# A change to a kernel

A Trainium2 kernel in raw Bass. Each change is traced through the code before it is run; then its result is given, and at the end why.

## The inputs

From the reference program:

~~~python
D_MODEL = 1024
BATCH = 1
SEQ = 256
DEPTH = 2
N_MEM = 256
HEAD_DIM = 64
N_MEM_HEADS = 4
MEM_WIDTH = N_MEM_HEADS * HEAD_DIM
CONV_WIDTH = D_MODEL - MEM_WIDTH
CONV_K = 3
N_Q_HEADS = CONV_WIDTH // HEAD_DIM
N_KV_HEADS = 4
GROUP = N_Q_HEADS // N_KV_HEADS
Q_WIDTH = N_Q_HEADS * HEAD_DIM
KV_WIDTH = N_KV_HEADS * HEAD_DIM
A_PROJ = 3 * CONV_WIDTH + MEM_WIDTH
B_PROJ = Q_WIDTH + MEM_WIDTH
WINDOW = 128
BLOCK = 128
REL_BUCKETS = 32
REL_MAX_DIST = 128
D_FF = ((8 * D_MODEL + 3 * 256 - 1) // (3 * 256)) * 256
N_A = DEPTH // 2
N_B = DEPTH - N_A
EPS = 1e-5
N_MIXERS = 2
N_ML_LAYERS = (DEPTH + 1) // 2
N_NSA_LAYERS = DEPTH // 2
RMS_EPS = 1e-6
LN_EPS = 1e-6
NEG_INF = -1e30
ML_INNER = 2 * D_MODEL
ML_HEADS = 4
ML_DH = ML_INNER // ML_HEADS
ML_CONV = 4
ML_QKV_BLK = 4
ML_NBLK = ML_INNER // ML_QKV_BLK
ML_CHUNK = 64
NSA_HEADS = 16
NSA_GROUPS = 4
NSA_HPG = NSA_HEADS // NSA_GROUPS
NSA_DK = 64
NSA_DV = 64
NSA_INNER = NSA_HEADS * NSA_DV
ROPE_DIM = NSA_DK // 4
def setup_inputs(seed=0):
    out = dict(first_inputs(seed))
    for name, value in second_inputs(seed + 1).items():
        if name != "x":
            out[name + "_2"] = value
    return out
def setup_inputs(seed=0):
    import zlib
    import numpy as np
    out = dict(_drawn_inputs(seed))
    spreads = {}
    factors = {'kv_norm': 3.934,
     'b_sinks': 6.75,
     'mem_norm': 7.967,
     'ml_conv_b_2': 3.077,
     'ml_ln_w_2': 5.395,
     'ml_skip_2': 8.0,
     'nsa_norm_2': 8.0,
     'nsa_b_gate_2': 8.0,
     'nsa_cmp_pe_2': 4.659,
     'final_norm_2': 2.957}
    for name, (base, spread) in spreads.items():
        noise = np.random.default_rng([zlib.crc32(name.encode()), seed]).standard_normal(out[name].shape)
        drawn = base * np.exp(spread * noise) if base else spread * noise
        out[name] = __import__('jax').numpy.asarray(drawn.astype(out[name].dtype))
    for name, factor in factors.items():
        out[name] = (out[name] * factor).astype(out[name].dtype)
    return out
~~~

## The kernel

This version passes the check below. Parts that the changes do not touch are left out, as marked.

~~~python
from contextlib import ExitStack
import numpy as np
import concourse.bass as bass
from concourse import mybir
F32 = mybir.dt.float32
F32R = mybir.dt.float32r
ALU = mybir.AluOpType
ACT = mybir.ActivationFunctionType
AX_X = mybir.AxisListType.X
P = 128
T = 256
D = 1024
KC = D // P
HD = 64
# ... lines 15 to 19 left out
NEG = -1e30
# ... lines 21 to 24 left out
NCMP = 15
# ... lines 26 to 31 left out
for _name, _n in (("mem_norm", 8), ("mix0", 8), ("ffn0", 8), ("kv", 8), ("mix1", 8), ("ffn1", 8), ("final1", 8),
                  ("ml", 8), ("nsa", 8), ("final2", 8), ("aconv", 18), ("mlconv", 64), ("mlconvb", 16), ("lnw", 16),
                  ("skip", 16), ("sinks", 12), ("bif", 1), ("bgate", 48), ("pe", 64), ("cmpmask", 30), ("cmpany", 2)):
# ... lines 35 to 39 left out
        self.u, self.n, self.bank, self.free = u, n, bank, free
# ... lines 41 to 50 left out
        bank = banks[len(out) % len(banks)] if isinstance(banks, list) else banks(e)
# ... lines 52 to 87 left out
def _ml_bank(e):
    kind, c = e
    if kind == "x":
# ... lines 91 to 102 left out
PAIRS = [("mem", 0, c) for c in range(2)] + [("swa", 0, c) for c in range(6)] + [("mem", 1, c) for c in range(2)]
# ... lines 104 to 122 left out
def swa_head(c, h):
    return 6 * (c // 3) + c % 3 + 3 * h
def pair_banks(t):
    return (0, 2) if t < PAIRS_A[1] else (2 * (t % 2), 2 * (t % 2) + 1)
# ... lines 127 to 129 left out
def build(nc, xT, x_d, memT, mem_d, stream, cols_d, ident_d, causal_d, bias_d, swamask_d, rope_d, sel_d, bd_d, mlw_d,
          gsel_d, gatew_d, w1_d, w2_d, rows_d, out):
    with ExitStack() as ctx:
        def sem(name):
            return ctx.enter_context(nc.semaphore(name))
# ... lines 135 to 137 left out
        def region(nbytes):
            at = top[0]
            top[0] += (nbytes + 31) // 32 * 32
            assert top[0] <= room, (top[0], room)
            return at
        def place(name, at, shape, dt=F32):
            return nc.alloc_sbuf_tensor_at(name, shape, dt, offset=base + at)
        def own(name, shape, dt=F32):
            n = int(np.prod(shape[1:])) * 4
            return place(name, region(n), shape, dt)
        raw = own("raw", [P, RAW, 1024])
        wh = own("wh", [P, RING, 1024], F32R)
        wl = own("wl", [P, RING, 1024], F32R)
        x = own("x", [P, 2, D])
        hxa_at = region(16384)
        hxa = place("hxa", hxa_at, [P, KC, 2, T], F32R)
        xsq_at = region(8192)
        xjunk = place("xjunk", xsq_at, [P, D])
        xo = place("xo", hxa_at, [P, D])
        grow2 = place("grow2", xsq_at + 4096, [P, D])
        gw8 = place("gw8", xsq_at + 4096, [P, 2, ML_CH, 32])
        R = own("R", [P, T])
        rm_at = region(T * 4)
        Rm = place("Rm", rm_at, [P, T])
        partner = place("partner", rm_at, [P, T])
        std_at = region(T * 4)
# ... lines 164 to 172 stand in the diff
        warm = eps[:, 3:4]
        gain2 = own("gain2", [P, KC])
        mcol = own("mcol", [P, 8])
        mssq, mstd, mrt = mcol[:, 0:2], mcol[:, 2:4], mcol[:, 4:6]
        ssq = own("ssq", [P, 8, 2])
        std2 = own("std2", [P, 8, 2])
        rt2 = own("rt2", [P, 8, 2])
        rml = own("rml", [P, 2])
        ms = own("ms", [P, 2])
        diag = own("diag", [P, 2, P])
        nmax = own("nmax", [P, 2, 6])
        sums = own("sums", [P, 3, 6])
        coef = own("coef", [P, 3, 6])
        esink = own("esink", [P, 2, 4])
        gates = own("gates", [P, 2, 48])
        gcol = own("gcol", [P, 2, 4])
        vmean = own("vmean", [P, 2])
        gwh = own("gwh", [P, KC, 48], F32R)
        gwl = own("gwl", [P, KC, 48], F32R)
        A = region(16384)
        B = region(16384)
        C = region(17792)
        Dr = region(16384)
        E = region(16384)
        F = region(12 * 384 * 4)
# ... lines 198 to 200 left out
        mem = place("mem", Dr + 8192, [P, KC, T])
# ... lines 202 to 219 left out
        nsinks = place("nsinks", E + 13376, [P, 12])
        biasm = place("biasm", F, [P, 12, 384])
        swamask = place("swamask", Dr + 4096, [P, 384])
# ... lines 223 to 261 left out
        blocks64 = place("blocks64", F, [P, 32 * 4 * NCMP + 4])
        blk = blocks64[:, 0:32 * 4 * NCMP].rearrange("p (v t g c) -> p v t g c", v=2, t=16, g=4)
# ... lines 264 to 274 left out
        h1 = place("h1", E + 11264, [P, 2, 4 * NCMP])
        n_y = place("n_y", E + 11776, [P, T])
        n_e = place("n_e", E + 12800, [P, 2, T])
        kcmp = place("kcmp", E + 14848, [P, 2, NCMP])
        vx = place("vx", E + 8192, [P, 2, 2, 2, HD])
        cs = place("cs", E + 14976, [P, 2, 4, NCMP])
# ... lines 281 to 285 left out
        ps = ctx.enter_context(nc.psum_tensor("ps", [P, 8, 512], F32))
        def col(name, i=0, n=1, rows=slice(0, P)):
            if name == "final1*ml":
                return gain2[:, i:i + 1]
            a = COLS[name][0] + i
            return cols[rows, a:a + n]
        landed = [sem(f"landed{i}") for i in range(RAW)]
        xT_landed = [sem(f"xT_landed{i}") for i in range(2)]
        x_landed, grow1_landed, grow2_landed = sem("x_landed"), sem("grow1_landed"), sem("grow2_landed")
        mem_landed, cols_landed, ident_landed, consts_landed, bias_landed, bd_landed, mlw_landed, w1_landed = (
            sem(n) for n in ("mem_landed", "cols_landed", "ident_landed", "consts_landed", "bias_landed", "bd_landed",
                             "mlw_landed", "w1_landed"))
        wh_ready, wl_ready, unit_done, proj_taken = (
            sem(n) for n in ("wh_ready", "wl_ready", "unit_done", "proj_taken"))
        consts_set, gain2_ready, gw_ready, bias_ready = (
            sem(n) for n in ("consts_set", "gain2_ready", "gw_ready", "bias_ready"))
        x_ready, memx_landed, mssq_ready, mstd_ready, mrt_ready, norms_landed, first_landed, half_hi, half_lo = (
            sem(n) for n in ("x_ready", "memx_landed", "mssq_ready", "mstd_ready", "mrt_ready", "norms_landed",
                             "first_landed", "half_hi", "half_lo"))
        x_turned, ssq_ready, std2_ready, rt2_ready, diag_ready, rrow_made, rrow_ready, x1_ready, out_ready, half_ready, xo_made, last_ready = (
            sem(n) for n in ("x_turned", "ssq_ready", "std2_ready", "rt2_ready", "diag_ready", "rrow_made",
                             "rrow_ready", "x1_ready", "out_ready", "half_ready", "xo_made", "last_ready"))
        xg_ready, ms_ready = sem("xg_ready"), sem("ms_ready")
        hi_ready, lo_ready = sem("hi_ready"), sem("lo_ready")
        swamask_landed = sem("swamask_landed")
        silu_ready, prod_ready, yhi_ready, y_ready, acc_done = (
            sem(n) for n in ("silu_ready", "prod_ready", "yhi_ready", "y_ready", "acc_done"))
        gu_done, h_ready, h_turned = (sem(n) for n in ("gu_done", "h_ready", "h_turned"))
        scores_ready, rowmax_ready, exp_ready, probs_ready, nsinks_ready = (
            sem(n) for n in ("scores_ready", "rowmax_ready", "exp_ready", "probs_ready", "nsinks_ready"))
        turned, pT_copied, pair_out = (sem(n) for n in ("turned", "pT_copied", "pair_out"))
        conv_ready, xconv_ready, qk_ready, qk_copied, v_done, vmean_ready, skip_ready, mbd_ready, gw8_ready, gw8_zeroed = (
            sem(n) for n in ("conv_ready", "xconv_ready", "qk_ready", "qk_copied", "v_done", "vmean_ready",
                             "skip_ready", "mbd_ready", "gw8_ready", "gw8_zeroed"))
        gsel_landed = sem("gsel_landed")
        gq_copied = sem("gq_copied")
        gsum_ready, g_negabs, g_ln, g_ready, g_m, g_em_ready, g_turned, gcol_ready = (
            sem(n) for n in ("gsum_ready", "g_negabs", "g_ln", "g_ready", "g_m", "g_em_ready", "g_turned",
                             "gcol_ready"))
        ml_scored, ml_rows_made, ml_rows_copied, ml_log_decayed, ml_decayed, ml_masked, ml_weighed, v_centred = (
            sem(n) for n in ("ml_scored", "ml_rows_made", "ml_rows_copied", "ml_log_decayed", "ml_decayed",
                             "ml_masked", "ml_weighed", "v_centred"))
        ml_summed, ml_den_ready, ml_squared, ml_parted, ml_part_copied, ml_sq_summed, ml_var_ready, ml_std_ready, ml_normed, ml_done = (
            sem(n) for n in ("ml_summed", "ml_den_ready", "ml_squared", "ml_parted", "ml_part_copied", "ml_sq_summed", "ml_var_ready",
                             "ml_std_ready", "ml_normed", "ml_done"))
        partners_zeroed, k_partners, q_partner, q_cos, q_sin, q_roped = (
            sem(n) for n in ("partners_zeroed", "k_partners", "q_partner", "q_cos", "q_sin", "q_roped"))
        n_scored, n_max, n_cmax, n_exp, n_cexp, n_coef, n_sel, n_win, n_cmp, n_turned, n_copied, n_out, n_zeroed = (
            sem(n) for n in ("n_scored", "n_max", "n_cmax", "n_exp", "n_cexp", "n_coef", "n_sel", "n_win", "n_cmp",
                             "n_turned", "n_copied", "n_out", "n_zeroed"))
        glog_done, glog_copied, glog_turned, glog_ready, gexp_ready = (
# ... lines 337 to 343 stand in the diff
        def z_of(c):
            if c < 2:
                return zpre[:, c, :]
            return zlo[:, c, :] if c < 8 else zhi[:, c - 8, :]
        NEEDS = {}
        for c in range(2):
            NEEDS["mem", 0, c] = PA["K", 0, 1].n + 1
            NEEDS["mem", 1, c] = PB["q", 6 + c].n + 1
        for c in range(6):
            NEEDS["swa", 0, c] = PB["q", c].n + 1
        for c in range(8):
            NEEDS["nsa", c] = PN["q", c].n + 1
        class Chain:
            def __init__(self, eng, s):
                self.eng, self.sem, self.n = eng, s, 0
            def __call__(self, ins):
                ins.then_inc(self.sem, 1)
                self.n += 1
                self.eng.wait_ge(self.sem, self.n)
        block = ctx.enter_context(nc.Block())
        @block.sync
        def _(sp):
# ... lines 366 to 380 left out
            sp.dma_start(mem[:], memT).then_inc(mem_landed, 16)
# ... lines 382 to 415 left out
        def _(pe):
# ... lines 417 to 490 left out
            def rrow(row, bank):
                pe.wait_ge(diag_ready, row + 1)
                for t in range(2):
                    mm = pe.matmul(ps[:, bank, t * P:t * P + P], ones[:], diag[:, t, :], start=True, stop=True)
# ... lines 495 to 535 left out
            def scores(t):
                kind, layer, c = PAIRS[t]
                if t >= 1:
                    pe.wait_ge(exp_ready, t if t < PAIRS_A[1] else t - 1)
                pe.wait_ge(proj_taken, NEEDS[kind, layer, c])
                banks = pair_banks(t)
                for st in range(2):
                    for h in range(2):
                        rows = slice(HD * h, HD * h + HD)
                        if kind == "mem":
# ... lines 546 to 553 left out
            def turn(t):
                kind, layer, c = PAIRS[t]
# ... lines 556 to 558 left out
                for h in range(2):
                    pr = prob[:, t % 2, 512 * h:512 * h + 512]
                    if kind == "mem":
# ... lines 562 to 569 left out
            def values(t):
                kind, layer, c = PAIRS[t]
# ... lines 572 to 574 left out
                if kind == "mem" and layer == 0:
                    pe.wait_ge(proj_taken, PA["V", 0].n + 1)
                for step in range(2):
                    for h in range(2):
                        rows = slice(HD * h, HD * h + HD)
                        pt = pT[:, t % 2, h, :]
                        if kind == "mem":
                            head = slice((2 * c + h) * HD, (2 * c + h) * HD + HD)
                            mm = pe.matmul(ps[rows, 6, 0:T], mv[:, layer, step, head], pt[:, step * T:step * T + T],
# ... lines 584 to 816 left out
            def compress():
                pe.wait_ge(w1_landed, 16)
                pe.wait_ge(blk_ready, 4)
                for t in range(16):
                    for kv in range(2):
                        at = (16 * kv + t) * 4 * NCMP
# ... lines 823 to 825 left out
            def compress_out(kv):
# ... lines 827 to 829 left out
                for g in range(4):
                    h1g = h1[:, kv, g * NCMP:g * NCMP + NCMP]
                    if kv == 0:
                        rows = slice(HD * (g % 2), HD * (g % 2) + HD)
                        mm = pe.matmul(ps[rows, 4, g // 2 * NCMP:g // 2 * NCMP + NCMP], w2[:, 0, :], h1g,
                                       start=True, stop=True)
                    else:
                        for st in range(2):
                            r0 = 2 * HD // 2 * (g % 2) + 32 * st
                            mm = pe.matmul(ps[r0:r0 + NCMP, 4, HD + g // 2 * HD:2 * HD + g // 2 * HD], h1g, w2[:, 1, :],
# ... lines 840 to 873 left out
            def n_scores(p):
# ... lines 875 to 883 left out
                for st in range(2):
# ... lines 885 to 891 left out
                    for h in range(2):
                        rows = slice(HD * h, HD * h + HD)
                        mm = pe.matmul(ps[:, 2 * h, 384 + NCMP * st:384 + NCMP * st + NCMP], nq[rows, p, tok],
# ... lines 895 to 993 left out
        def _(act):
# ... lines 995 to 1012 left out
            def high_pair(src, hx, gain, p):
                for k in (2 * p, 2 * p + 1):
                    act.activation(hx[:, k, 0, :], src[:, k, :], ACT.Copy, scale=col(gain, k)).then_inc(hi_ready, 1)
            def square(q, t, junk=xjunk, src=x):
                act.activation(junk[:], src[:, t, :], ACT.Square, accum_out=ssq[:, q, t:t + 1]).then_inc(ssq_ready, 1)
# ... lines 1018 to 1024 left out
            def root2(q, e):
                act.activation(std2[:, q, :], ssq[:, q, :], ACT.Sqrt, bias=eps[:, e:e + 1], scale=1.0 / D)\
                    .then_inc(std2_ready, 1)
            def highs(hx, gain, stage, turned, banks, before=None):
                for k in range(KC):
# ... lines 1030 to 1035 left out
                    act.activation(hx[:, k, 0, :], ps[:, banks[b], h * T:h * T + T], ACT.Copy,
                                   scale=col(gain, k)).then_inc(hi_ready, 1)
            def attend(a, b, plan, fills, out_plan):
                n = b - a
                done = 0
                for i in range(max(n + 3, len(fills) + 1)):
                    f = fills[i] if i < len(fills) else []
                    cs = [e for e in fills[i - 1] if e[0] == "c"] if 1 <= i <= len(fills) else []
                    if cs:
                        for e in f[:1]:
                            ahead_of(plan[e], e)
                        for e in cs:
# ... lines 1048 to 1050 left out
                    if not cs:
# ... lines 1052 to 1084 left out
                pair_high(a + 6)
                copy_turned(a + 7)
                ahead(PB_OUT["out", 1])
                pair_high(a + 7)
                for k in range(2, KC):
                    ahead(PB_OUT["out", k])
            def exps(t):
                kind, layer, c = PAIRS[t]
                act.wait_ge(rowmax_ready, t + 1)
                if t >= 2:
                    act.wait_ge(turned, t - 1)
                b = t % 2
                banks = pair_banks(t)
                for h in range(2):
                    for st in range(2):
# ... lines 1100 to 1106 stand in the diff
                e.then_inc(exp_ready, 1)
            def copy_turned(t):
                act.wait_ge(turned, t + 1)
                if t >= 2:
                    act.wait_ge(pair_out, t - 1)
                n = 2 * T if PAIRS[t][0] == "mem" else 384
                act.activation(pT[:, t % 2, :, 0:n], ps[:, 4:6, 0:n], ACT.Copy).then_inc(pT_copied, 1)
            def pair_high(t):
                kind, layer, c = PAIRS[t]
                act.wait_ge(pair_out, t + 1)
                act.activation(y[:, c + (6 if kind == "mem" else 0), 0, :], ps[:, 6, 0:T], ACT.Copy)\
                    .then_inc(yhi_ready, 1)
            def high(src, slot, m):
                act.wait_ge(prod_ready, m + 1)
                act.activation(y[:, slot, 0, :], src, ACT.Copy).then_inc(yhi_ready, 1)
            def ffn(plan, f, q, s0, y0, rnd, gain):
# ... lines 1123 to 1131 left out
                def group(g, i=None):
# ... lines 1133 to 1136 left out
                    for t in range(2):
# ... lines 1138 to 1141 left out
                        act.activation(f_s[:, t, :], ps[:, bank + t, 0:T], ACT.Silu, scale=rt2[:, q, t:t + 1])\
# ... lines 1143 to 1194 left out
            for j, e in enumerate(A_PRE):
# ... lines 1196 to 1199 left out
                if 1 <= j <= 4:
                    high_pair(mem, hxm, "mem_norm", j - 1)
                if j and A_PRE[j - 1][0] == "c":
                    high(t_y[:], A_PRE[j - 1][1], A_PRE[j - 1][1])
                if j == 6:
                    act.wait_ge(memx_landed, 16)
                    for t in range(2):
                        act.activation(memx[:, t, :], memx[:, t, :], ACT.Square, accum_out=mssq[:, t:t + 1])\
                            .then_inc(mssq_ready, 1)
                    act.wait_ge(mssq_ready, 2)
                    act.activation(mstd, mssq, ACT.Sqrt, bias=eps[:, 0:1], scale=1.0 / D).then_inc(mstd_ready, 1)
# ... lines 1211 to 1222 left out
            act.activation(warm, eps[:, 0:1], ACT.Exp)
# ... lines 1224 to 1231 left out
            for c in range(ML_CH + 3):
                if c < ML_CH:
                    if c == 0:
# ... lines 1235 to 1238 left out
                        for t in range(2):
                            e = act.activation(std2[:, Q_ML, t:t + 1], ssq[:, Q_ML, t:t + 1], ACT.Sqrt,
                                               bias=eps[:, 1:2], scale=ms[:, t:t + 1])
# ... lines 1242 to 1250 left out
                if 1 <= c <= ML_CH:
                    act.wait_ge(conv_ready, c)
                    act.activation(xconv[:, c - 1, :], cacc[:], ACT.Silu, bias=col("mlconvb", c - 1))\
                        .then_inc(xconv_ready, 1)
                if c == 1:
# ... lines 1256 to 1258 left out
                    for t in range(2):
                        act.activation(x[:, t, :], xg[:, t, :], ACT.Copy, scale=rt2[:, Q_FINAL1, t:t + 1])\
                            .then_inc(x1_ready, 1)
                if c >= 3:
# ... lines 1263 to 1265 left out
                    if b % 4 == 3:
                        act.wait_ge(v_done, b + 1)
                        for st in range(2):
                            act.activation(mvt[:, st, 512 * (b // 4):512 * (b // 4) + 512], ps[:, (2, 7)[st], :],
                                           ACT.Copy, scale=-1.0 / 512, accum_out=vmean[:, st:st + 1])\
                                .then_inc(vmean_ready, 1)
                    act.activation(skipx[:, b, :], xconv[:, b, :], ACT.Copy, scale=col("skip", b))\
# ... lines 1273 to 1279 left out
            link(act.activation(g_e[:], g_n[:], ACT.Exp))
            act.activation(g_e[:], g_e[:], ACT.Ln, bias=eps[0:4, 2:3]).then_inc(g_ln, 1)
            act.wait_ge(g_m, 1)
            act.activation(g_em[32:36, :], g_n[:], ACT.Exp, scale=-1.0).then_inc(g_em_ready, 1)
            ahead(PM["z", 2].u)
            ahead(PM["z", 3].u)
            def decays(h):
# ... lines 1287 to 1289 left out
                act.activation(h_w[:, h % 2, 0:384], h_w[:, h % 2, 0:384], ACT.Exp).then_inc(ml_decayed, 1)
# ... lines 1291 to 1300 left out
            for h in range(ML_HEADS):
# ... lines 1302 to 1329 left out
                act.activation(h_t[:], h_t[:], ACT.Sqrt, bias=eps[:, 1:2]).then_inc(ml_std_ready, 1)
# ... lines 1331 to 1339 left out
            for j, e in enumerate(N_PRE):
                if j == 11:
                    act.wait_ge(h1_sum, 1)
                    act.activation(h1t[:], ps[:, 1, 0:P], ACT.Silu).then_inc(h1_silu, 1)
                ahead_of(PN[e], e)
                if j == 9:
                    act.wait_ge(glog_done, 1)
                    act.activation(glog[:], ps[0:48, 4, T:2 * T], ACT.Copy).then_inc(glog_copied, 1)
                if j == 11:
                    act.wait_ge(glog_ready, 1)
                    act.activation(gates[:], gates[:], ACT.Exp, scale=-1.0).then_inc(gexp_ready, 1)
            def n_exps(t):
                act.wait_ge(n_max, t + 1)
                if t >= 3:
                    act.wait_ge(n_turned, t - 2)
                for st in range(2):
# ... lines 1356 to 1362 stand in the diff
            def n_window(t):
                act.wait_ge(n_coef, t + 1)
                for st in range(2):
                    pr = nprob[:, t % 3, 384 + st * P:512 + 2 * st * P]
                    e = act.activation(pr, pr, ACT.Copy, scale=coef[:, t % 3, 2 + st:3 + st])
                e.then_inc(n_win, 1)
            def n_copy(t):
                act.wait_ge(n_turned, t + 1)
                if t >= 2:
                    act.wait_ge(n_out, t // 2)
                if t % 2 == 0:
                    act.activation(npT[:, 0, 0:512], ps[:, 4, 0:512], ACT.Copy)
                    e = act.activation(npT[:, 0, 512:896], ps[:, 5, 0:384], ACT.Copy)
                else:
                    e = act.activation(npT[:, 1, :].rearrange("p (b c) -> p b c", b=2)[:, :, 0:384],
# ... lines 1378 to 1382 left out
            for p in range(N_PAIRS):
# ... lines 1384 to 1392 left out
                act.activation(cs[:, p % 2, :, :], cs[:, p % 2, :, :], ACT.Exp).then_inc(n_cexp, 1)
# ... lines 1394 to 1398 left out
                if p == 0:
                    act.wait_ge(cmp_sum, 2)
                    act.wait_ge(n_zeroed, 1)
                    for g in range(2):
                        for st in range(2):
                            r = slice(HD * g + 32 * st, HD * g + 32 * st + NCMP)
# ... lines 1405 to 1417 left out
                for e in N_FILL[p]:
                    if e[0] == "z":
                        act.wait_ge(proj_taken, PN[e].n + 1)
                        act.activation(n_e[:, e[1] % 2, :], zs[:, e[1], :], ACT.Tanh, scale=0.5).then_inc(z_tanh, 1)
# ... lines 1422 to 1432 left out
            act.activation(std2[:, Q_FINAL2, 0:1], ssq[:, Q_FINAL2, 0:1], ACT.Sqrt, bias=eps[:, 1:2],
                           scale=1.0 / D).then_inc(std2_ready, 1)
            for half, dst in enumerate((ms[:, 0:1], ssq[:, Q_FINAL2, 1:2])):
                o = slice(512 * half, 512 * half + 512)
                act.wait_ge(x_ready, 4 * 5 + 3 + half)
                act.activation(xjunk[:, o], x[:, 1, o], ACT.Square, accum_out=dst).then_inc(ssq_ready, 1)
            act.wait_ge(ssq_ready, 2 * Q_FINAL2 + 3)
            act.wait_ge(half_ready, 1)
            act.activation(std2[:, Q_FINAL2, 1:2], ssq[:, Q_FINAL2, 1:2], ACT.Sqrt, bias=ms[:, 1:2],
                           scale=1.0 / D).then_inc(std2_ready, 1)
            act.wait_ge(rt2_ready, Q_FINAL2 + 2)
            act.wait_ge(xo_made, 2)
            act.activation(xo[:, 640:D], xo[:, 640:D], ACT.Copy, scale=rt2[:, Q_FINAL2, 1:2]).then_inc(last_ready, 1)
# ... lines 1446 to 1448 left out
        def _(dve):
            link = Chain(dve, dve_chain)
# ... lines 1451 to 1457 left out
            def lows(src, hx, gain, stage, k0=0, k1=KC):
                for k in range(k0, k1):
                    dve.wait_ge(hi_ready, 8 * stage + k + 1)
                    dve.scalar_tensor_tensor(out=hx[:, k, 1, :], in0=src[:, k, :], scalar=col(gain, k),
                                             in1=hx[:, k, 0, :].bitcast(F32), op0=ALU.mult, op1=ALU.subtract)\
                        .then_inc(lo_ready, 1)
            def lows_turned(hx, gain, stage, banks):
                for k in range(KC):
                    b, h = TURN_AT[k]
                    dve.wait_ge(hi_ready, 8 * stage + (1, 3, 3, 4, 6, 6, 8, 8)[k])
                    dve.scalar_tensor_tensor(out=hx[:, k, 1, :], in0=ps[:, banks[b], h * T:h * T + T],
                                             scalar=col(gain, k), in1=hx[:, k, 0, :].bitcast(F32), op0=ALU.mult,
# ... lines 1470 to 1474 left out
            def diagonal(r):
                for t in range(2):
                    e = dve.tensor_scalar(diag[:, t, :], ident[:], r[:, t:t + 1], None, ALU.mult)
# ... lines 1478 to 1482 left out
            def take_from(u, bank, dst, r, scale=None):
                dve.wait_ge(unit_done, u + 1)
                src = ps[:, bank, 0:T]
                if scale is None:
                    dve.tensor_tensor(dst, src, r[:], ALU.mult).then_inc(proj_taken, 1)
                else:
                    dve.scalar_tensor_tensor(out=dst, in0=src, scalar=scale, in1=r[:], op0=ALU.mult,
# ... lines 1490 to 1494 left out
            def take(c, dst, r, scale=None):
                take_from(c.u, c.bank, dst, r, scale)
# ... lines 1497 to 1502 left out
            def residual(rnd, u_last, order=BY_HALF):
                for p, (t, half) in enumerate(order):
# ... lines 1505 to 1509 left out
                    dve.tensor_tensor(x[:, t, o], x[:, t, o], ps[:, 2 * t + half, :], ALU.add).then_inc(x_ready, 1)
# ... lines 1511 to 1529 left out
                    for e in fills[i] if i < len(fills) else []:
                        ahead_of(plan[e], e)
                        take_fill(e)
                    if i >= max(n, len(fills)):
                        ahead(out_plan["out", done])
                        done += 1
                for k in range(done, KC - 1):
                    ahead(out_plan["out", k])
            def maxima(t):
                kind, layer, c = PAIRS[t]
                nm = nmax[:, t % 2, 0:4]
                dve.wait_ge(scores_ready, t + 1)
                if kind == "mem":
                    for h in range(2):
                        sa = ps[:, pair_banks(t)[h], :].rearrange("p (s m) -> p s m", s=2)
# ... lines 1545 to 1558 stand in the diff
                if PAIRS[t][0] == "swa":
                    link(dve.tensor_tensor(sums[:, b, 0:4], sums[:, b, 0:4], esink[:, b, :], ALU.add))
                link(dve.reciprocal(coef[:, b, 0:4], sums[:, b, 0:4]))
                for h in range(2):
                    for st in range(2):
                        o = slice(st * T, st * T + T) if PAIRS[t][0] == "mem" else slice(st * P, st * P + P + st * P)
                        pr = prob[:, b, 512 * h + o.start:512 * h + o.stop]
                        e = dve.tensor_scalar(pr, pr, coef[:, b, 2 * h + st:2 * h + st + 1], None, ALU.mult)
                e.then_inc(probs_ready, 1)
            def pair_low(t):
                kind, layer, c = PAIRS[t]
                low_part(ps[:, 6, 0:T], c + (6 if kind == "mem" else 0), Y_OF_PAIR[t])
            def ffn(plan, f, q, s0, y0, rnd, u_last, gain, stage, between, later=None):
                u0 = plan["gu", 0, 0]
                def ahead_at(u, i):
# ... lines 1574 to 1631 left out
            dve.tensor_tensor(gain2[:], col("final1", 0, KC), col("ml", 0, KC), ALU.mult).then_inc(gain2_ready, 1)
# ... lines 1633 to 1635 left out
            def take_a(e):
# ... lines 1637 to 1641 left out
                elif e[0] == "qm":
                    take(c, qm[:, e[1], :], R, scale=SCALE)
# ... lines 1644 to 1650 left out
                link(dve.tensor_scalar(t_y[:], cu[:, 0:T], col("aconv", j), None, ALU.mult))
                for tap in (1, 2):
                    link(dve.scalar_tensor_tensor(out=t_y[:], in0=cu[:, tap:tap + T],
                                                  scalar=col("aconv", 6 * tap + j), in1=t_y[:], op0=ALU.mult,
                                                  op1=ALU.add))
# ... lines 1656 to 1658 left out
            for j, e in enumerate(A_PRE):
# ... lines 1660 to 1679 left out
                if 1 <= j <= 4:
                    lows(mem, hxm, "mem_norm", 1, 2 * j - 2, 2 * j)
# ... lines 1682 to 1702 left out
            dve.tensor_scalar(nsinks[:], col("sinks", 0, 12), -1.0, None, ALU.mult).then_inc(nsinks_ready, 1)
# ... lines 1704 to 1706 left out
            def take_q(c):
                take(PB["q", c], qm[:, c, :], R, scale=SCALE)
# ... lines 1709 to 1743 left out
            def score_weights():
                dve.wait_ge(mlw_landed, 16)
                link(dve.tensor_tensor(wkr, wkr, bdc[:, 0:ML_CH, :].unsqueeze(2).to_broadcast([P, ML_CH, 4, 4]), ALU.mult))
                link(dve.tensor_reduce(m4[:], wkr, AX_X, ALU.add))
                dve.tensor_tensor(mbd[:].rearrange("p c (b s) -> p c b s", s=4),
                                  blkmask.unsqueeze(1).to_broadcast([P, ML_CH, 32, 4]),
                                  m4[:].unsqueeze(2).to_broadcast([P, ML_CH, 32, 4]), ALU.mult).then_inc(mbd_ready, 1)
            def gate_sum_weights():
                link(dve.tensor_tensor(wifr, wifr, bdc.unsqueeze(2).to_broadcast([P, 3 * ML_CH, 8, 4]), ALU.mult))
                link(dve.tensor_reduce(g8[:], wifr, AX_X, ALU.add))
                dve.wait_ge(gw8_zeroed, 1)
                dve.tensor_tensor(gw8[:, 0, :, 0:8], g8[:, 0:ML_CH, :], g8[:, ML_CH:2 * ML_CH, :], ALU.add)
# ... lines 1756 to 1765 left out
            def centre(h):
                for st in range(2):
                    dve.wait_ge(vmean_ready, 2 * h + st + 1)
                    v = mvt[:, st, 512 * h:512 * h + 512]
                    e = dve.tensor_scalar(v, ps[:, (2, 7)[st], :], vmean[:, st:st + 1], None, ALU.add)
# ... lines 1771 to 1773 left out
            for c in range(ML_CH + 4):
                if c < ML_CH:
# ... lines 1776 to 1801 left out
                    link(dve.tensor_scalar(cacc[:], xp[:, 0:T], col("mlconv", c), None, ALU.mult))
                    for tap in (1, 2, 3):
                        e = dve.scalar_tensor_tensor(out=cacc[:], in0=xp[:, tap:tap + T],
                                                     scalar=col("mlconv", ML_CH * tap + c), in1=cacc[:],
                                                     op0=ALU.mult, op1=ALU.add)
# ... lines 1807 to 1820 left out
            dve.tensor_scalar(g_i[:], ps[0:4, 3, 0:T], col("bif", rows=slice(0, 4)), None, ALU.add)
            link(dve.tensor_scalar(g_f[:], ps[32:36, 3, 0:T], col("bif", rows=slice(32, 36)), None, ALU.add))
# ... lines 1823 to 1828 left out
            link(dve.tensor_tensor_scan(g_F[:], g_f[:], g_n[:], 0.0, ALU.mult, ALU.add))
# ... lines 1830 to 1832 left out
            link(dve.tensor_tensor(g_n[:], g_F[:], g_M[:], ALU.add))
# ... lines 1834 to 1837 left out
            def decays(h):
                dve.wait_ge(ml_rows_made, h + 1)
                w = h_w[:, h % 2, :]
                dve.tensor_scalar(w[:, 0:T], ps[:, 2, 0:T], gcol[:, 0, h:h + 1], 0.0, ALU.add, ALU.min)
                dve.tensor_scalar(w[:, T:T + P], ps[:, 2, P:T], gcol[:, 1, h:h + 1], 0.0, ALU.add, ALU.min)\
# ... lines 1843 to 1865 left out
            def add_skip(h):
# ... lines 1867 to 1869 left out
                dve.tensor_tensor(xc, xc, h_sq[:], ALU.add).then_inc(ml_done, 1)
# ... lines 1871 to 1883 left out
            for h in range(ML_HEADS):
# ... lines 1885 to 1928 left out
                for c in range(4):
                    if h == ML_HEADS - 1 and c == 2:
                        gated(9, 11)
                    e = dve.scalar_tensor_tensor(out=h_sq[:, c, :], in0=ps[:, 6 + c // 2, c % 2 * T:c % 2 * T + T],
                                                 scalar=col("lnw", 4 * h + c), in1=h_a[:], op0=ALU.mult,
# ... lines 1934 to 1947 left out
            def rotate():
                dve.wait_ge(k_partners, 16 * 4 * 5)
                p4 = nqr[:, 3:7, :]
                dve.tensor_tensor(p4, p4, rope[:, 1, :].unsqueeze(1).to_broadcast([P, 4, T]), ALU.mult)
                link(dve.tensor_tensor(kk[:], kk[:], rope[:, 0, :].unsqueeze(1).to_broadcast([P, 4, T]), ALU.mult))
                dve.tensor_tensor(kk[:], kk[:], p4, ALU.add).then_inc(q_roped, 4)
                dve.tensor_tensor(nqr[:, 7, :], nqr[:, 7, :], rope[:, 1, :], ALU.mult)
                link(dve.tensor_tensor(nqr[:, 0, :], nq[:, 0, :], rope[:, 0, :], ALU.mult))
                dve.tensor_tensor(nqr[:, 0, :], nqr[:, 0, :], nqr[:, 7, :], ALU.add).then_inc(q_roped, 1)
            for j, e in enumerate(N_PRE):
# ... lines 1958 to 1967 left out
                if j == 11:
                    dve.wait_ge(gexp_ready, 1)
                    link(dve.tensor_scalar(gates[:], gates[:], 1.0, None, ALU.add))
                    link(dve.reciprocal(gates[:], gates[:]))
                    for st in range(2):
                        g0 = gates[:, st, :].rearrange("p (h r) -> p r h", r=3)[:, 0, :]
                        b = dve.tensor_scalar(g0, g0, col("cmpany", st), None, ALU.mult)
                    link(b)
                    dve.wait_ge(cmp_sum, 1)
                    dve.tensor_copy(kcmp[:].rearrange("p k c -> p (k c)"), ps[:, 4, 0:2 * NCMP])\
# ... lines 1978 to 1982 left out
                elif e[0] == "q":
                    take(c, nq[:, e[1], :], R, scale=SCALE)
                elif j:
                    take(c, {"kc": kraw, "vc": vraw, "ks": ks, "kw": kw}[e[0]][:, e[1], :], R)
                if j == 9:
                    dve.wait_ge(glog_turned, 1)
                    for st in range(2):
                        b = dve.scalar_tensor_tensor(out=gates[:, st, :], in0=ps[:, 4, 64 + 48 * st:112 + 48 * st],
                                                     scalar=rt2[:, Q_NSA, st:st + 1], in1=col("bgate", 0, 48),
                                                     op0=ALU.mult, op1=ALU.add)
                    b.then_inc(glog_ready, 1)
                if j == 10:
                    dve.wait_ge(h1_turned, 1)
                    dve.tensor_copy(h1[:], ps[:, 2, 0:P].rearrange("p (v c) -> p v c", v=2)[:, :, 0:4 * NCMP])\
                        .then_inc(h1_ready, 1)
            def take_n(e):
                if e[0] == "q":
                    take(PN[e], nq[:, e[1], :], R, scale=SCALE)
                else:
# ... lines 2002 to 2020 stand in the diff
            def n_cmp_probs(p):
                dve.wait_ge(n_cexp, p + 1)
                h = nsa_head(2 * p)
                c4 = cs[:, p % 2, :, :]
                link(dve.tensor_reduce(csum[:, p % 2, :], c4, AX_X, ALU.add))
                link(dve.reciprocal(ccoef[:, p % 2, :], csum[:, p % 2, :]))
                cf = ccoef[:, p % 2, :].rearrange("p (h s) -> p h s", h=2)
                link(dve.tensor_tensor(cf, cf, gates[:, :, 3 * h:3 * h + 13:12].rearrange("p s h -> p h s"), ALU.mult))
                if p == 0:
                    dve.wait_ge(n_zeroed, 1)
                if p >= 2:
                    dve.wait_ge(n_turned, 2 * p - 3)
                dve.tensor_tensor(pc[:, p % 2, :].rearrange("p (x k) -> p x k", k=32)[:, :, 0:NCMP], c4,
                                  ccoef[:, p % 2, :].unsqueeze(2).to_broadcast([P, 4, NCMP]), ALU.mult)\
                    .then_inc(n_cmp, 1)
            def n_probs(t):
# ... lines 2037 to 2041 left out
                link(dve.reciprocal(cf, sums[:, t % 3, 0:4]))
# ... lines 2043 to 2050 left out
            def n_gate(c):
                dve.wait_ge(z_tanh, c + 1)
                dve.scalar_tensor_tensor(out=zs[:, c, :], in0=n_e[:, c % 2, :], scalar=1.0, in1=zs[:, c, :], op0=ALU.add,
                                         op1=ALU.mult).then_inc(z_silu, 1)
                dve.wait_ge(z_silu, c + 1)
# ... lines 2056 to 2108 left out
            def add(p):
# ... lines 2110 to 2115 left out
                dve.tensor_tensor(x[:, t, o], x[:, t, o], ps[:, 2 * t + half, :], ALU.add).then_inc(x_ready, 1)
# ... lines 2117 to 2120 left out
            add(0)
            add(1)
# ... lines 2123 to 2127 left out
            for half in range(2):
                o = slice(512 * half, 512 * half + 512)
                add(2 + half)
                dve.wait_ge(x_ready, 4 * 5 + 3 + half)
                dve.tensor_tensor(xo[:, o], x[:, 1, o], grow2[:, o], ALU.mult).then_inc(xo_made, 1)
                if half == 0:
                    dve.wait_ge(ssq_ready, 2 * Q_FINAL2 + 2)
                    dve.tensor_scalar(ms[:, 1:2], ms[:, 0:1], 1.0 / D, EPS2, ALU.mult, ALU.add).then_inc(half_ready, 1)
# ... lines 2136 to 2139 left out
        def _(pool):
            pool.wait_ge(unit_done, PF0["gu", 0, 0])
            for dst, src in ((causal[:], causal_d), (rope[:], rope_d), (sel4[:], sel_d),
# ... lines 2143 to 2145 left out
            pool.dma_start(swamask[:], swamask_d).then_inc(swamask_landed, 16)
            pool.wait_ge(swamask_landed, 16)
            for h in range(12):
                pool.wait_ge(unit_done, PF0["gu", 0, 0] + 8 + 4 * h)
                pool.dma_start(biasm[:, h, :], bias_d[:, h, :]).then_inc(bias_landed, 16)
                pool.wait_ge(bias_landed, 16 * (h + 1))
                nc.gpsimd.tensor_tensor(biasm[:, h, :], biasm[:, h, :], swamask[:], ALU.add).then_inc(bias_ready, 1)
# ... lines 2153 to 2159 left out
            def skip(h):
# ... lines 2161 to 2163 left out
                nc.gpsimd.tensor_tensor(xc, xc, h_sq[:], ALU.add).then_inc(ml_done, 1)
# ... lines 2165 to 2175 left out
            def blocks(kv, kc):
                view = (kraw, vraw)[kv][:, kc, :].rearrange("p (b a q) -> p a b q", a=8, q=2)
                for par in range(2):
                    rows = slice(HD * par, HD * par + HD)
                    pos = col("pe", 32 * kv, 32, rows).rearrange("p (a q) -> p a q", q=2)
                    for q in range(2):
                        for th in range(2):
                            e = nc.gpsimd.tensor_tensor(
                                blk[HD * q:HD * q + HD, kv, 8 * th:8 * th + 8, 2 * kc + par, :],
                                view[rows, :, th:th + NCMP, q],
                                pos[:, 8 * th:8 * th + 8, q].unsqueeze(2).to_broadcast([HD, 8, NCMP]), ALU.add)
# ... lines 2187 to 2190 left out
            nc.gpsimd.memset(blocks64[:, 32 * 4 * NCMP:32 * 4 * NCMP + 4], 0.0).then_inc(partners_zeroed, 1)
# ... lines 2192 to 2199 left out
            for c in range(1, N_PAIRS):
# ... lines 2201 to 2207 left out
                nc.gpsimd.tensor_tensor(nqr[:, c, :], nqr[:, c, :], partner[:], ALU.add).then_inc(q_roped, 1)
def stream_units(a):
# ... lines 2210 to 2218 left out
    def ffn(i):
        g, u, d = a["w_gate"][i], a["w_up"][i], a["w_down"][i]
        def group(n):
            c = slice(2 * P * n, 2 * P * n + 2 * P)
            gu = np.concatenate([g[:, c], u[:, c]], 1)
# ... lines 2224 to 2230 left out
    def head_cols(heads):
        return np.concatenate([np.arange(h * HD, h * HD + HD) for h in heads])
# ... lines 2233 to 2246 left out
    pairs = [head_cols([swa_head(c, 0), swa_head(c, 1)]) for c in range(6)] + [np.arange(768 + P * c, 896 + P * c)
# ... lines 2248 to 2254 left out
    for kind, c in PM:
        chunk(w, c * P + (2048 if kind == "z" else 0))
# ... lines 2257 to 2273 left out
def lay_out(a):
    f = np.float32
    cols = np.zeros((P, NCOLS), f)
# ... lines 2277 to 2279 left out
    def col(v):
        return np.asarray(v).reshape(-1, P).T
    put("mem_norm", col(a["mem_norm"]))
    put("mix0", col(a["norm_mix"][0]))
    put("mix1", col(a["norm_mix"][1]))
    put("ffn0", col(a["norm_ffn"][0]))
    put("ffn1", col(a["norm_ffn"][1]))
    put("kv", col(a["kv_norm"]))
    put("final1", col(a["final_norm"]))
    put("ml", col(a["ml_norm_2"][0]))
    put("nsa", col(a["nsa_norm_2"][0]))
    put("final2", col(a["final_norm_2"]))
    put("aconv", np.concatenate([col(a["a_conv_w"][0, t]) for t in range(3)], 1))
    put("mlconv", np.concatenate([col(a["ml_conv_w_2"][0, t]) for t in range(4)], 1))
    put("mlconvb", col(a["ml_conv_b_2"][0]))
    put("lnw", col(a["ml_ln_w_2"][0]))
    put("skip", col(a["ml_skip_2"][0]))
# ... lines 2297 to 2302 left out
    put("pe", np.concatenate([pe, pe], 0))
    pos = np.arange(T).reshape(2, P).T
    ends = 16 * np.arange(NCMP) + 31
    put("cmpmask", np.where(ends[None, None, :] <= pos[:, :, None], 0, NEG).reshape(P, 30))
    put("cmpany", (pos >= 31).astype(f))
    q = np.arange(P)[:, None]
    j = np.arange(P)[None, :]
    dist = np.concatenate([q - j, q + P - j, q - j], 1)
    ok = (dist >= 0) & (dist < P)
    dd = np.maximum(dist, 0)
    large = 16 + (np.log(np.maximum(dd, 1).astype(f) / f(16)) / f(np.log(8.0)) * f(16)).astype(np.int32)
    bucket = np.where(dd < 16, dd, np.minimum(large, 31))
    bias = np.asarray(a["rel_bias"])[bucket].transpose(0, 2, 1)
    inv = f(500000.0) ** (-np.arange(0, 16, 2, dtype=f) / f(16))
    ang = np.arange(T, dtype=f)[:, None] * inv[None, :].astype(f)
    rope = np.zeros((P, 2, T), f)
# ... lines 2319 to 2324 left out
    sel = np.zeros((36, 4, P), f)
    for h in range(4):
        sel[h, h] = sel[32 + h, h] = 1
    bd = np.zeros((P, ML_CH, P), f)
# ... lines 2329 to 2333 left out
    wkr = np.repeat(qkv[1].transpose(1, 0, 3, 2).reshape(32, 1, -1), 4, 1).reshape(P, -1)
    w = np.asarray(a["ml_w_if_2"])[0].reshape(3, ML_CH, 32, 4, 8)
    wifr = np.repeat(w.transpose(2, 0, 1, 4, 3).reshape(32, 1, -1), 4, 1).reshape(P, -1)
    own = np.repeat(np.repeat(np.eye(32, dtype=f), 4, 0), 4, 1)
    mlw = np.concatenate([bdc, wkr, wifr, own], 1)
    gsel = np.zeros((P, 36), f)
    for part in range(4):
        for m in range(4):
            gsel[32 * part + m, m] = gsel[32 * part + 4 + m, 32 + m] = 1
    gatew = np.asarray(a["nsa_w_in_2"])[0][:, 3584:3632].reshape(KC, P, 48).transpose(1, 0, 2)
    w1 = np.asarray(a["nsa_cmp_w1_2"])[0].reshape(2, 16, P, P).transpose(2, 0, 1, 3)
    w2 = np.asarray(a["nsa_cmp_w2_2"])[0].transpose(1, 0, 2)
    return {
        "xT": np.asarray(a["x"])[0].reshape(T, KC, P).transpose(2, 1, 0),
        "x": np.asarray(a["x"])[0].reshape(2, P, D).transpose(1, 0, 2),
# ... lines 2349 to 2355 stand in the diff
def kernel(**inputs):
    from concourse import bacc
    from concourse.bass_utils import run_bass_kernel_spmd
    arrays = lay_out({k: np.asarray(v) for k, v in inputs.items()})
    arrays = {f"{k}_dram": np.ascontiguousarray(v) for k, v in arrays.items()}
    nc = bacc.Bacc("TRN2", target_bir_lowering=False, num_devices=1)
    args = [nc.dram_tensor(k, v.shape, mybir.dt.from_np(v.dtype), kind="ExternalInput").ap()
            for k, v in arrays.items()]
    out = nc.dram_tensor("out_dram", (P, 2, D), F32, kind="ExternalOutput").ap()
    build(nc, *args, out)
    r = run_bass_kernel_spmd(nc, [arrays], core_ids=[0])
    got = np.asarray(r.results[0]["out_dram"])
    return np.ascontiguousarray(got.transpose(1, 0, 2).reshape(1, T, D))
~~~

## The check

Each version is built for the chip and then run in the instruction-level simulator with its race detector on. The run must end, and the outputs must be finite and agree with the reference within bounds. A version can fail by a data race, a semaphore race, a deadlock, NaN or inf, wrong values, a read of memory that it has not written, or a refusal by the build. The simulator fills memory that was never written with NaN and refuses most reads of bytes that still belong to an earlier tile. The race detector takes semaphore waits and drains, with what follows from them, as order. Queue order serves between TensorE's matmuls and transposes, except in the row-tile case below; on another engine it does not order a compute instruction's write after an earlier compute instruction's read, whatever the distance. It also counts as data races, when nothing orders them, two engines on one PSUM bank and 32-partition quadrant, reads included; two matmuls from different row tiles of one tiling mode into one bank and quadrant; and two Pool instructions in which different Q7 cores both read or both write the same 16 partitions, the cores being counted from each operand's start partition. A wait on an engine's compute instruction covers its earlier compute instructions. Most reads of SBUF or PSUM bytes last written under another tensor's name are refused, padding included.

## Change 1, to the kernel above

~~~diff
--- before.py
+++ after.py
@@ -164,9 +164,8 @@
         cols = own("cols", [P, NCOLS])
         ident = own("ident", [P, P])
         ones = own("ones", [P, P])
-        causal = own("causal", [P, P])
+        causal = own("causal", [P, 2 * P])
         rope = own("rope", [P, 2, T])
-        region(P * 4)
         sel4 = own("sel4", [36, 4, P])
         w2 = own("w2", [P, 2, HD])
         eps = own("eps", [P, 4])
@@ -337,7 +336,7 @@
             sem(n) for n in ("glog_done", "glog_copied", "glog_turned", "glog_ready", "gexp_ready"))
         blk_ready, h1_sum, h1_silu, h1_turned, h1_ready, cmp_sum, cmp_ready = (
             sem(n) for n in ("blk_ready", "h1_sum", "h1_silu", "h1_turned", "h1_ready", "cmp_sum", "cmp_ready"))
-        z_tanh, z_silu = (sem(n) for n in ("z_tanh", "z_silu"))
+        z_tanh, z_silu, cs_made = (sem(n) for n in ("z_tanh", "z_silu", "cs_made"))
         dve_chain, act_chain, out_stored = sem("dve_chain"), sem("act_chain"), sem("out_stored")
         def em_of(h):
             return ps[:, (7, 3)[h], 0:T] if h < 2 else ps[:, 4, T:2 * T]
@@ -1100,7 +1099,8 @@
                         o = slice(st * T, st * T + T) if kind == "mem" else slice(st * P, st * P + P + st * P)
                         j = 2 * h + st
                         e = act.activation(prob[:, b, 512 * h + o.start:512 * h + o.stop], ps[:, banks[h], o], ACT.Exp,
-                                           bias=nmax[:, b, j:j + 1], accum_out=sums[:, b, j:j + 1])
+                                           bias=nmax[:, b, j:j + 1], scale=1.0 if kind == "mem" else -1.0,
+                                           accum_out=sums[:, b, j:j + 1])
                     if kind == "swa":
                         e = act.activation(esink[:, b, 2 * h:2 * h + 2], nmax[:, b, 2 * h:2 * h + 2], ACT.Exp,
                                            bias=col("sinks", swa_head(c, h)))
@@ -1356,7 +1356,7 @@
                     o = slice(st * P, st * P + P + st * P)
                     for b in range(2):
                         e = act.activation(nprob[:, t % 3, 384 * b + o.start:384 * b + o.stop],
-                                           ps[:, 2 * (t % 2) + b, o], ACT.Exp,
+                                           ps[:, 2 * (t % 2) + b, o], ACT.Exp, scale=-1.0,
                                            bias=nmax[:, t % 2, 2 * b + st:2 * b + st + 1],
                                            accum_out=sums[:, t % 3, 2 * b + st:2 * b + st + 1])
                 e.then_inc(n_exp, 1)
@@ -1545,14 +1545,15 @@
                         e = dve.tensor_reduce(nm[:, 2 * h:2 * h + 2], sa, AX_X, ALU.max, negate=True)
                     e.then_inc(rowmax_ready, 1)
                     return
-                h0 = swa_head(c, 0)
-                sa = ps[:, 2 * (t % 2):2 * (t % 2) + 2, 0:384]
-                nm = nm.rearrange("p (h s) -> p h s", h=2)
-                link(dve.tensor_tensor(sa, sa, biasm[:, h0:h0 + 4:3, :], ALU.add))
-                dve.tensor_reduce(nm[:, :, 0], sa[:, :, 0:P], AX_X, ALU.max, negate=True)
-                link(dve.tensor_reduce(nm[:, :, 1], sa[:, :, P:384], AX_X, ALU.max, negate=True))
-                dve.tensor_tensor(nm, nm, nsinks[:, h0:h0 + 4:3].unsqueeze(2).to_broadcast([P, 2, 2]), ALU.min)\
-                    .then_inc(rowmax_ready, 1)
+                for h in range(2):
+                    head = swa_head(c, h)
+                    for st in range(2):
+                        o = slice(st * P, st * P + P + st * P)
+                        sa = ps[:, pair_banks(t)[h], o]
+                        e = dve.tensor_tensor_reduce(out=sa, in0=sa, in1=biasm[:, head, o], scale=-1.0,
+                                                     scalar=nsinks[:, head:head + 1], op0=ALU.add, op1=ALU.min,
+                                                     accum_out=nm[:, 2 * h + st:2 * h + st + 1])
+                e.then_inc(rowmax_ready, 1)
             def probs(t):
                 b = t % 2
                 dve.wait_ge(exp_ready, t + 1)
@@ -2002,19 +2003,21 @@
                     take(PN[e], zs[:, e[1], :], R)
             def n_maxima(t):
                 dve.wait_ge(n_scored, t + 1)
-                both = ps[:, 2 * (t % 2):2 * (t % 2) + 2, :]
-                diag = both.rearrange("p a (i c) -> p a i c", c=T)[:, :, :, 0:P]
-                dve.tensor_tensor(diag, diag, causal[:].unsqueeze(1).unsqueeze(1).to_broadcast([P, 2, 2, P]), ALU.add)                    .then_inc(dve_chain, 1)
-                link.n += 1
+                for b in range(2):
+                    for st in range(2):
+                        sa = ps[:, 2 * (t % 2) + b, st * P:st * P + P + st * P]
+                        e = dve.tensor_tensor_reduce(out=sa, in0=sa, in1=causal[:, P - st * P:2 * P], scale=-1.0,
+                                                     scalar=-NEG, op0=ALU.add, op1=ALU.min,
+                                                     accum_out=nmax[:, t % 2, 2 * b + st:2 * b + st + 1])
+                e.then_inc(n_max, 1)
                 if t >= 4:
                     dve.wait_ge(n_cmp, t // 2 - 1)
-                link(dve.tensor_tensor(cs[:, t // 2 % 2, 2 * (t % 2):2 * (t % 2) + 2, :].rearrange("p s n -> p (s n)"),
-                                       ps[:, 2 * (t % 2), 384:384 + 2 * NCMP], col("cmpmask", 0, 2 * NCMP), ALU.add))
-                nm = nmax[:, t % 2, 0:4].rearrange("p (a s) -> p a s", s=2)
-                dve.tensor_reduce(nm[:, :, 0], both[:, :, 0:P], AX_X, ALU.max, negate=True)
-                dve.tensor_reduce(nm[:, :, 1], both[:, :, P:384], AX_X, ALU.max, negate=True).then_inc(n_max, 1)
+                e = dve.tensor_tensor(cs[:, t // 2 % 2, 2 * (t % 2):2 * (t % 2) + 2, :].rearrange("p s n -> p (s n)"),
+                                      ps[:, 2 * (t % 2), 384:384 + 2 * NCMP], col("cmpmask", 0, 2 * NCMP), ALU.add)
+                e.then_inc(cs_made, 1)
             def n_cmp_shift(p):
                 c4 = cs[:, p % 2, :, :]
+                dve.wait_ge(cs_made, 2 * p + 2)
                 link(dve.tensor_reduce(csum[:, p % 2, :], c4, AX_X, ALU.max))
                 dve.tensor_tensor(c4, c4, csum[:, p % 2, :].unsqueeze(2).to_broadcast([P, 4, NCMP]), ALU.subtract)\
                     .then_inc(n_cmax, 1)
@@ -2349,7 +2352,7 @@
         "memT": np.asarray(a["mem"])[0].reshape(T, KC, P).transpose(2, 1, 0),
         "mem": np.asarray(a["mem"])[0].reshape(2, P, D).transpose(1, 0, 2),
         "stream": stream_units(a), "cols": cols, "ident": np.eye(P, dtype=f),
-        "causal": np.where(j <= q, 0, NEG).astype(f), "bias": bias, "swamask": np.where(ok, 0, NEG).astype(f),
+        "causal": np.concatenate([np.zeros((P, P), f), np.where(j <= q, 0, NEG).astype(f)], 1), "bias": bias, "swamask": np.where(ok, 0, NEG).astype(f),
         "rope": rope, "sel": sel, "bd": bd, "mlw": mlw, "gsel": gsel, "gatew": gatew, "w1": w1, "w2": w2,
         "rows": np.stack([np.broadcast_to(np.asarray(a[n]), (P, D)) for n in ("final_norm", "final_norm_2")]),
     }
~~~

### Trace

1. Hunks, in order.
- Hunk 1: `causal` grows from [P, P] to [P, 2 * P], and the unnamed `region(P * 4)` after `rope` goes.
- Hunk 2: new semaphore `cs_made`.
- Hunk 3: `exps` uses scale -1.0 for "swa" pairs and 1.0 for "mem".
- Hunk 4: `n_exps` uses scale -1.0.
- Hunk 5: `maxima`, swa branch: the add, two reduces and `min` become four `tensor_tensor_reduce` into `nmax`, in place on the score banks.
- Hunk 6: `n_maxima`: four `tensor_tensor_reduce` on banks 2*(t%2)+b, with `n_max` on the last. The compressed-score add into `cs` now follows that increment and signals `cs_made`. `n_cmp_shift` waits on `cs_made`.
- Hunk 7: host `causal` becomes [zeros | mask].

2. Space. `causal` took 512 B per partition and the removed region took 512 B. The new `causal` takes 1024 B, so the total is unchanged. Only `rope` moves, by 512 B. The discarded region had no name, so no tensor lay on it by its return value. The load `(causal[:], causal_d)` uses whole tensors, 256 columns on each side, so every byte is written before use. Its wait is unseen but covers the same DMA. This closes.

3. Does the sign convention of `maxima` hold? With s the score and m the bias, `tensor_tensor_reduce` with `scale=-1.0` leaves -(s+m) in PSUM. `op1=ALU.min` from `nsinks` gives min(-sink, min(-(s+m))) = -max(sink, s+m). The old code took the negated max and then `min` with `nsinks`, which is the same number. In `exps`, -1.0 * (-(s+m)) + nmax = s+m-max. Mem pairs keep `negate=True` and scale 1.0. `esink` still reads `nmax` plus the sink. The values agree.

4. Slices in `maxima`. st=0: o = 0:128. st=1: o = 128:384. `biasm[:, head, o]` has widths 128 and 256, like `sa`. `swa_head(c, 1)` is `swa_head(c, 0)` + 3, the old step of 3. `pair_banks(t)` for t >= PAIRS_A[1] gives 2*(t%2) and 2*(t%2)+1, the old banks. The value of PAIRS_A is left out. `nm[:, 2h+st]` is the index that `exps` reads as j = 2h+st. No mismatch.

5. Operand legality. `in0` and `out` are fp32 PSUM, `in1` is SBUF, and the scalar is a [P, 1] fp32 SBUF pointer or an immediate. VectorE allows one tensor input from PSUM and 4-byte writes there. The Trainium skill's PSUM page states this, and the operands keep to it. How the builder defines this call is not printed.

6. Were the removed links in `maxima` needed? The first link ordered the add before the reduces. Now each instruction reads and writes its own slice, and the four slices and four `nmax` columns are disjoint, so none reads another's result. `nsinks` was formerly read after a link and is now read at once. Its writer increments `nsinks_ready`, whose wait is left out. Nothing is concluded from that.

7. Is `nmax[:, t%2]` still being read by ACT when it is rewritten? For t=4 the writer waits `scores_ready` >= 5. `scores(4)` came after `exp_ready` >= 3 or 4, and either covers `exps(2)`, the earlier reader of slot 0. `rowmax_ready` is on the last instruction, which covers the earlier three. This is ordered.

8. Mask in `n_maxima`. st=0: `sa` is columns 0:128 and `causal[:, 128:256]` is the mask. st=1: `sa` is 128:384 and `causal[:, 0:256]` is 128 zeros then the mask, so columns 256:384 get it. The old `diag` view covered 0:128 and 256:384. The seed 1e30 never beats the diagonal entry. A masked entry becomes +1e30, and the exponent about -1e30, giving 0. The values match the old ones.

9. Order around `n_max`. Old order: the add reading `ps[:, 2 * (t % 2), 384:384 + 2 * NCMP]` was linked, then came the reduces, the last with `n_max`. Every DVE access of both banks was covered by `n_max`. New order for t=0:
- Four reduces on banks 0 and 1, the last with `n_max` += 1.
- Then `dve.tensor_tensor(cs..., ps[:, 0, 384:414], ...)` with `cs_made` += 1.
ACT in `n_exps(0)` does `act.wait_ge(n_max, 1)` and then reads `ps[:, 0, 0:128]`, the same bank on all four quadrants.

10. Does anything order the `cs` add with those reads? `n_exps` waits on `n_max` and, for t >= 3, on `n_turned` >= t-2, which speaks of an earlier pair. The printed wait on `cs_made` is DVE's own in `n_cmp_shift`. ACT could inherit the order through `n_cmax`, which comes after both tiles of p, if it took that wait before `n_exps(2p)`. The lines around the calls, 1384 to 1392, are left out. The code's shape places the `cs` exponential after `n_exps(2p)`, and `n_cmax` is named for that exponential. Nothing in the printed `n_exps` holds it back.

11. Middle and last trips. t=5: banks 2 and 3. After `n_max` reaches 6, DVE has still to pass `dve.wait_ge(n_cmp, 1)` and read bank 2 columns 384:414. Last t=15: bank 2 again, the add likewise after `n_max`. Disjoint columns do not help. The Trainium skill's PSUM page says that ScalarE and VectorE reads on one bank and 32-partition quadrant collide, reads against reads included.

12. Further consequence: `n_exp` used to cover the `cs` read through `n_max`. PE refilling the bank after `n_exp` for t+2 no longer has that cover from this chain. The printed part of `n_scores` lacks its waits, so this stays a secondary risk.

13. `cs_made`: +1 per t, so n_maxima(2p+1) brings it to 2p+2, exactly what `n_cmp_shift(p)` awaits. With DVE calling both before the shift, there is no deadlock. The `link.n += 1` pairing goes away together with its manual increment on `dve_chain`, so the counts stay equal.

14. Weighing. Arithmetic, space, masks and counts hold. The fault is that `n_max` is released before DVE's last read of bank 2*(t%2), leaving ACT's exponentials of the first tile unordered with it. The remaining doubts are a hidden ACT wait and the builder's handling of `tensor_tensor_reduce`. The forecast is a data race by PSUM bank conflict.

Verdict before the run: it fails with a data race (chance of passing: 12 in 100).

### Result

The version failed with a data race.

~~~text
PsumBankConflict: PSUM bank conflict (core 0): Activation READ(ps) and the earlier DVE READ(ps) both use PSUM bank 0, partitions 0-31, and nothing orders them: the earlier instruction is DVE instruction #897 and engine Activation is only synchronized with DVE instructions through #896.
Prior Instruction I-8812 : DVE TensorTensor out=[dt.float32@cs_162_set:[[120, 128], [1, 30]]] in=[dt.float32@ps_set+384:[[4096, 128], [1, 30]], dt.float32@cols_61_set+335:[[367, 128], [1, 30]]] op=AluOpType.add  update:S[cs_made]++1
Current Instruction I-6917 : ACT Activation wait:S[n_max]>=1 out=[dt.float32@nprob_165_set:[[2304, 128], [1, 128]], dt.float32@sums_78_set:[[18, 128], [1, 1]]] in=[dt.float32@ps_set:[[4096, 128], [1, 128]], dt.float32@nmax_77_set:[[12, 128], [1, 1]], -1, 0] func=ActivationFunctionType.Exp 
~~~

## Trying a fix

Step 9 found this. DVE #897 is its `cs` add for t=0, which reads bank 0 at offset 384; `S[n_max]>=1` synchronizes Activation only through #896, the fourth reduce. The repair must put the add under `n_max`, so it goes before the reduces, which also covers step 12.

~~~diff
--- before.py
+++ after.py
@@ -2004,4 +2004,9 @@
             def n_maxima(t):
                 dve.wait_ge(n_scored, t + 1)
+                if t >= 4:
+                    dve.wait_ge(n_cmp, t // 2 - 1)
+                e = dve.tensor_tensor(cs[:, t // 2 % 2, 2 * (t % 2):2 * (t % 2) + 2, :].rearrange("p s n -> p (s n)"),
+                                      ps[:, 2 * (t % 2), 384:384 + 2 * NCMP], col("cmpmask", 0, 2 * NCMP), ALU.add)
+                e.then_inc(cs_made, 1)
                 for b in range(2):
                     for st in range(2):
@@ -2011,9 +2016,4 @@
                                                      accum_out=nmax[:, t % 2, 2 * b + st:2 * b + st + 1])
                 e.then_inc(n_max, 1)
-                if t >= 4:
-                    dve.wait_ge(n_cmp, t // 2 - 1)
-                e = dve.tensor_tensor(cs[:, t // 2 % 2, 2 * (t % 2):2 * (t % 2) + 2, :].rearrange("p s n -> p (s n)"),
-                                      ps[:, 2 * (t % 2), 384:384 + 2 * NCMP], col("cmpmask", 0, 2 * NCMP), ALU.add)
-                e.then_inc(cs_made, 1)
             def n_cmp_shift(p):
                 c4 = cs[:, p % 2, :, :]
~~~

`n_max` now covers the compressed read and the four reduces, so `n_exps` and anything ordered after `n_exp` follow every DVE access of the bank. `cs_made` still rises once per tile. The `n_cmp` wait stood before `n_max` in the passing kernel too, so a deadlock is unlikely. No space changes. The left-out waits, notably for `nsinks`, and values not yet compared remain the risk. Chance of passing: 86 in 100.

The patched version passed the check.

The pass confirms that `n_max` after the compressed read orders the reported pair, and that the new reduces build and agree in value; the patched version was not run on a chip. The patch cures the fault. It gives up the early release of `n_max`: the exponentials no longer overlap the `cs` add, and from t=4 the reduces wait for `n_cmp`. The text of the try says that the add must come under `n_max` and so goes before the reduces. That is too strong: by the printed code, having `n_exps` also wait for `cs_made` to reach t + 1 would order the reported pair too. That was not run. The other hunks were not tested alone.

## Why change 1 failed

The rule that decides is bank × quadrant, from the Trainium skill's PSUM page: ScalarE and VectorE reads of one bank and quadrant collide even on disjoint columns. Before change 1 the add was issued ahead of the two reduces, and the increment on the last reduce covered it.

On a chip the result could be wrong when the two reads overlap. The page measured ScalarE-read with VectorE-read raising `PSUM_COLLISION` and mostly returning wrong data. This kernel was not run on a chip.

The trace in hindsight. Steps 9 and 10 decided it, and they hold. Step 10 inferred from naming, with the calls left out, that ACT takes `n_cmax` only after `n_exps(2p)`; the result settles that no hidden wait ordered the reported pair. Step 5's doubt about how the builder handles `tensor_tensor_reduce` is settled by the patched version, which keeps those calls and passes. The second risk in step 12, the bank refilled after `n_exp`, appears in no message and was not run alone; in the patched version `n_max` covers the add again, so the chain through `n_exp` is back. Steps 4, 6 and 13 leaned on left-out lines for PAIRS_A, the `nsinks_ready` wait and the call order; the pass brought up no fault there.

To carry over. When a DVE block that reads or writes a PSUM bank is reordered, check that another engine, before it next touches that bank in the same quadrants, still waits, directly or through another engine, for an increment on the block's last access there or on a later compute instruction or drain of DVE, reads of other columns included. The wait may be on the old semaphore or on another.
